# FFN start-up: splitting the first two hidden tiles later, and reordering ACT, DVE and PE work ahead of the seven-product loop

A Trainium2 kernel in raw Bass, reviewed for correctness before it was run.

## The reference

~~~python
import jax, jax.numpy as jnp
from jax import lax
import numpy as np
D_MODEL = 1024
BATCH = 1
SEQ = 512
DEPTH = 1
N_META = 16
ATT_HEADS = 8
ATT_HEAD_DIM = D_MODEL // 16
ATT_WIDTH = ATT_HEADS * ATT_HEAD_DIM
KV_LATENT = D_MODEL // 8
IDX_HEADS = 4
IDX_DIM = D_MODEL // 16
TOPK_MAX = 256
Q_BLOCK = 128
ML_HEADS = 4
ML_V_DIM = D_MODEL // 8
ML_QK_DIM = ML_V_DIM // 2
ML_WIDTH = ML_HEADS * ML_V_DIM
ML_CHUNK = 64
CONV_WIDTH = 4
GATE_SOFTCAP = 15.0
M_INIT = -1e30
D_FF = ((8 * D_MODEL // 3 + 255) // 256) * 256
LN_EPS = 1e-5
IN_SIZES = (ATT_WIDTH, KV_LATENT, IDX_HEADS * IDX_DIM, IDX_DIM, IDX_HEADS,
            2 * ML_HEADS * ML_QK_DIM, ML_WIDTH, ML_WIDTH, ML_HEADS, ML_HEADS)
D_IN = sum(IN_SIZES)
kernel_name = "hymba_dsa_mlstm_macaron_deepnorm"
def layer_norm(x, g, b):
    x32 = x.astype(jnp.float32)
    mu = jnp.mean(x32, axis=-1, keepdims=True)
    var = jnp.mean(jnp.square(x32 - mu), axis=-1, keepdims=True)
    return ((x32 - mu) * lax.rsqrt(var + LN_EPS) * g + b).astype(x.dtype)
def rms_norm(x, g):
    x32 = x.astype(jnp.float32)
    return (x32 * lax.rsqrt(jnp.mean(jnp.square(x32), axis=-1, keepdims=True) + LN_EPS) * g).astype(x.dtype)
def swiglu(x, w_gate, w_up, w_down):
    return (jax.nn.silu(x @ w_gate) * (x @ w_up)) @ w_down
def softcap(x):
    return GATE_SOFTCAP * jnp.tanh(x / GATE_SOFTCAP)
def causal_dwconv(x, w):
    t_len = x.shape[1]
    xp = jnp.pad(x, ((0, 0), (CONV_WIDTH - 1, 0), (0, 0)))
    return sum(xp[:, j:j + t_len] * w[j] for j in range(CONV_WIDTH))
def dsa_block(qpos, q_lat, q_idx, w_idx, c_kv, k_idx, topk):
    t_len = c_kv.shape[1]
    logits = jnp.einsum('bqhd,bsd->bqhs', q_idx, k_idx).astype(jnp.float32)
    score = jnp.einsum('bqhs,bqh->bqs', jax.nn.relu(logits), w_idx.astype(jnp.float32))
    causal = jnp.arange(t_len)[None, :] <= qpos[:, None]
    score = jnp.where(causal[None], score, -jnp.inf)
    _, sel = lax.top_k(score, topk)
    kv_sel = jax.vmap(lambda c, i: c[i])(c_kv, sel)
    s = jnp.einsum('bqhc,bqkc->bqhk', q_lat, kv_sel).astype(jnp.float32) * (ATT_HEAD_DIM ** -0.5)
    valid = sel <= qpos[None, :, None]
    s = jnp.where(valid[:, :, None, :], s, -jnp.inf)
    p = jax.nn.softmax(s, axis=-1).astype(c_kv.dtype)
    return jnp.einsum('bqhk,bqkc->bqhc', p, kv_sel)
def dsa_attention(q_lat, q_idx, w_idx, c_kv, k_idx):
    bsz, t_len = c_kv.shape[:2]
    s_len = t_len - N_META
    topk = min(TOPK_MAX, s_len // 4)
    out_meta = dsa_block(jnp.arange(N_META), q_lat[:, :N_META], q_idx[:, :N_META],
                         w_idx[:, :N_META], c_kv, k_idx, topk)
    nb = s_len // Q_BLOCK
    def blocks(a):
        a = a[:, N_META:]
        return jnp.moveaxis(a.reshape(bsz, nb, Q_BLOCK, *a.shape[2:]), 1, 0)
    pos = (N_META + jnp.arange(s_len)).reshape(nb, Q_BLOCK)
    out = lax.map(lambda xs: dsa_block(xs[0], xs[1], xs[2], xs[3], c_kv, k_idx, topk),
                  (pos, blocks(q_lat), blocks(q_idx), blocks(w_idx)))
    out = jnp.moveaxis(out, 0, 1).reshape(bsz, s_len, *q_lat.shape[2:])
    return jnp.concatenate([out_meta, out], axis=1)
def mlstm_chunk(state, inp):
    c_st, n_st, m_st = state
    q, k, v, ig, lf = inp
    chunk = q.shape[2]
    b = jnp.cumsum(lf, axis=-1)
    causal = jnp.tril(jnp.ones((chunk, chunk), dtype=bool))
    d = jnp.where(causal, b[..., :, None] - b[..., None, :] + ig[..., None, :], -jnp.inf)
    inter = b + m_st[..., None]
    m_t = jnp.maximum(jnp.max(d, axis=-1), inter)
    w_inter = jnp.exp(inter - m_t)
    s = jnp.einsum('bhld,bhsd->bhls', q, k) * jnp.exp(d - m_t[..., None])
    num = jnp.einsum('bhls,bhsv->bhlv', s, v) + w_inter[..., None] * jnp.einsum('bhvd,bhld->bhlv', c_st, q)
    den = jnp.sum(s, axis=-1) + w_inter * jnp.einsum('bhd,bhld->bhl', n_st, q)
    h = num / jnp.maximum(jnp.abs(den), jnp.exp(-m_t))[..., None]
    b_end = b[..., -1]
    g = b_end[..., None] - b + ig
    m_new = jnp.maximum(b_end + m_st, jnp.max(g, axis=-1))
    decay = jnp.exp(b_end + m_st - m_new)
    wg = jnp.exp(g - m_new[..., None])
    c_new = decay[..., None, None] * c_st + jnp.einsum('bhl,bhlv,bhld->bhvd', wg, v, k)
    n_new = decay[..., None] * n_st + jnp.einsum('bhl,bhld->bhd', wg, k)
    return (c_new, n_new, m_new), h
def mlstm_chunkwise(q, k, v, ig, lf):
    bsz, nh, t_len, dk = q.shape
    dv = v.shape[-1]
    s_len = t_len - N_META
    nc = s_len // ML_CHUNK
    state = (jnp.zeros((bsz, nh, dv, dk), jnp.float32), jnp.zeros((bsz, nh, dk), jnp.float32),
             jnp.full((bsz, nh), M_INIT, jnp.float32))
    state, h_meta = mlstm_chunk(state, (q[:, :, :N_META], k[:, :, :N_META], v[:, :, :N_META],
                                        ig[:, :, :N_META], lf[:, :, :N_META]))
    def chunks(a):
        a = a[:, :, N_META:]
        return jnp.moveaxis(a.reshape(bsz, nh, nc, ML_CHUNK, *a.shape[3:]), 2, 0)
    _, h_real = lax.scan(mlstm_chunk, state, (chunks(q), chunks(k), chunks(v), chunks(ig), chunks(lf)))
    h_real = jnp.moveaxis(h_real, 0, 2).reshape(bsz, nh, s_len, dv)
    return jnp.concatenate([h_meta, h_real], axis=2)
def hybrid_mixer(x, w_in, w_uk, w_uv, kv_norm_g, conv_w, b_igate, b_fgate, ml_norm_g, w_out):
    bsz, t_len, _ = x.shape
    split_points = np.cumsum(IN_SIZES)[:-1].tolist()
    q_a, c_kv, q_idx, k_idx, w_idx, qk_m, v_m, o_m, i_m, f_m = jnp.split(x @ w_in, split_points, axis=-1)
    q_a = q_a.reshape(bsz, t_len, ATT_HEADS, ATT_HEAD_DIM)
    c_kv = rms_norm(c_kv, kv_norm_g)
    q_lat = jnp.einsum('bthd,hdc->bthc', q_a, w_uk)
    q_idx = q_idx.reshape(bsz, t_len, IDX_HEADS, IDX_DIM)
    w_idx = w_idx * (IDX_HEADS ** -0.5 * IDX_DIM ** -0.5)
    o_lat = dsa_attention(q_lat, q_idx, w_idx, c_kv, k_idx)
    y_att = jnp.einsum('bthc,hcd->bthd', o_lat, w_uv).reshape(bsz, t_len, ATT_WIDTH)
    qk_m = jax.nn.silu(causal_dwconv(qk_m, conv_w))
    q_m, k_m = jnp.split(qk_m, 2, axis=-1)
    def to_heads(a, dim):
        return a.reshape(bsz, t_len, ML_HEADS, dim).transpose(0, 2, 1, 3).astype(jnp.float32)
    ig = softcap(i_m + b_igate).astype(jnp.float32).transpose(0, 2, 1)
    lf = jax.nn.log_sigmoid(softcap(f_m + b_fgate).astype(jnp.float32)).transpose(0, 2, 1)
    h = mlstm_chunkwise(to_heads(q_m, ML_QK_DIM), to_heads(k_m, ML_QK_DIM) * (ML_QK_DIM ** -0.5),
                        to_heads(v_m, ML_V_DIM), ig, lf)
    mu = jnp.mean(h, axis=-1, keepdims=True)
    var = jnp.mean(jnp.square(h - mu), axis=-1, keepdims=True)
    h = (h - mu) * lax.rsqrt(var + LN_EPS) * ml_norm_g.reshape(ML_HEADS, ML_V_DIM)[:, None, :]
    h = h.transpose(0, 2, 1, 3).reshape(bsz, t_len, ML_WIDTH).astype(x.dtype)
    y_ml = jax.nn.sigmoid(o_m) * h
    return jnp.concatenate([y_att, y_ml], axis=-1) @ w_out
def setup_inputs(seed: int = 0) -> dict:
    key = jax.random.key(seed)
    ks = jax.random.split(key, 24)
    beta = (8 * DEPTH) ** -0.25
    f32 = jnp.float32
    def nrm(k, shape, scale):
        return jax.random.normal(k, shape, f32) * scale
    return {
        "x": nrm(ks[0], (BATCH, SEQ, D_MODEL), 1.0),
        "meta_tokens": nrm(ks[1], (N_META, D_MODEL), 1.0),
        "ln1_g": 1.0 + nrm(ks[2], (DEPTH, D_MODEL), 0.02),
        "ln1_b": nrm(ks[3], (DEPTH, D_MODEL), 0.02),
        "ffn1_w_gate": nrm(ks[4], (DEPTH, D_MODEL, D_FF), D_MODEL ** -0.5),
        "ffn1_w_up": nrm(ks[5], (DEPTH, D_MODEL, D_FF), D_MODEL ** -0.5),
        "ffn1_w_down": nrm(ks[6], (DEPTH, D_FF, D_MODEL), D_FF ** -0.5 * beta),
        "w_in": nrm(ks[7], (DEPTH, D_MODEL, D_IN), D_MODEL ** -0.5),
        "w_uk": nrm(ks[8], (DEPTH, ATT_HEADS, ATT_HEAD_DIM, KV_LATENT), ATT_HEAD_DIM ** -0.5),
        "w_uv": nrm(ks[9], (DEPTH, ATT_HEADS, KV_LATENT, ATT_HEAD_DIM), KV_LATENT ** -0.5),
        "kv_norm_g": 1.0 + nrm(ks[10], (DEPTH, KV_LATENT), 0.02),
        "conv_w": nrm(ks[11], (DEPTH, CONV_WIDTH, 2 * ML_HEADS * ML_QK_DIM), CONV_WIDTH ** -0.5),
        "b_igate": nrm(ks[12], (DEPTH, ML_HEADS), 0.1),
        "b_fgate": jnp.linspace(3.0, 6.0, ML_HEADS, dtype=f32)[None, :] + nrm(ks[13], (DEPTH, ML_HEADS), 0.1),
        "ml_norm_g": 1.0 + nrm(ks[14], (DEPTH, ML_WIDTH), 0.02),
        "w_out": nrm(ks[15], (DEPTH, D_MODEL, D_MODEL), D_MODEL ** -0.5 * beta),
        "ln2_g": 1.0 + nrm(ks[16], (DEPTH, D_MODEL), 0.02),
        "ln2_b": nrm(ks[17], (DEPTH, D_MODEL), 0.02),
        "ffn2_w_gate": nrm(ks[18], (DEPTH, D_MODEL, D_FF), D_MODEL ** -0.5),
        "ffn2_w_up": nrm(ks[19], (DEPTH, D_MODEL, D_FF), D_MODEL ** -0.5),
        "ffn2_w_down": nrm(ks[20], (DEPTH, D_FF, D_MODEL), D_FF ** -0.5 * beta),
        "ln3_g": 1.0 + nrm(ks[21], (DEPTH, D_MODEL), 0.02),
        "ln3_b": nrm(ks[22], (DEPTH, D_MODEL), 0.02),
    }
def reference(x, meta_tokens, ln1_g, ln1_b, ffn1_w_gate, ffn1_w_up, ffn1_w_down, w_in, w_uk, w_uv,
              kv_norm_g, conv_w, b_igate, b_fgate, ml_norm_g, w_out, ln2_g, ln2_b,
              ffn2_w_gate, ffn2_w_up, ffn2_w_down, ln3_g, ln3_b):
    alpha = (2 * DEPTH) ** 0.25
    bsz = x.shape[0]
    meta = jnp.broadcast_to(meta_tokens.astype(x.dtype)[None], (bsz, N_META, x.shape[-1]))
    h = jnp.concatenate([meta, x], axis=1)
    for l in range(DEPTH):
        h = layer_norm(alpha * h + 0.5 * swiglu(h, ffn1_w_gate[l], ffn1_w_up[l], ffn1_w_down[l]),
                       ln1_g[l], ln1_b[l])
        h = layer_norm(alpha * h + hybrid_mixer(h, w_in[l], w_uk[l], w_uv[l], kv_norm_g[l], conv_w[l],
                                                b_igate[l], b_fgate[l], ml_norm_g[l], w_out[l]),
                       ln2_g[l], ln2_b[l])
        h = layer_norm(alpha * h + 0.5 * swiglu(h, ffn2_w_gate[l], ffn2_w_up[l], ffn2_w_down[l]),
                       ln3_g[l], ln3_b[l])
    return h[:, N_META:]
_drawn_inputs = setup_inputs
def setup_inputs(seed=0):
    import zlib
    import numpy as np
    out = dict(_drawn_inputs(seed))
    spreads = {}
    factors = {'kv_norm_g': 8.0,
     'b_igate': 64.0,
     'ml_norm_g': 44.838,
     'ln2_g': 2.832,
     'ln2_b': 2.835,
     'ln3_g': 7.568,
     'ln3_b': 7.78}
    for name, (base, spread) in spreads.items():
        noise = np.random.default_rng([zlib.crc32(name.encode()), seed]).standard_normal(out[name].shape)
        drawn = base * np.exp(spread * noise) if base else spread * noise
        out[name] = __import__('jax').numpy.asarray(drawn.astype(out[name].dtype))
    for name, factor in factors.items():
        out[name] = (out[name] * factor).astype(out[name].dtype)
    return out
~~~

## The kernel before

This version passed the check below.

Parts that the change does not touch are left out, as marked.

~~~python
from contextlib import ExitStack
import numpy as np
import concourse.bass as bass
from concourse import mybir
F32 = mybir.dt.float32
F32R = mybir.dt.float32r
ALU = mybir.AluOpType
ACT = mybir.ActivationFunctionType
AX = mybir.AxisListType
P = 128
D = 1024
KT = D // P
N_META = 16
SEQ = 512
T = N_META + SEQ
HT = T // 2
D_FF = 2816
FT = D_FF // P
ATT_H, ATT_D, LAT = 8, 64, 128
IDX_H = 4
TOPK = min(256, SEQ // 4)
ML_H, ML_DV = 4, 128
CONV = 4
SOFTCAP = 15.0
EPS = 1e-5
ALPHA = 2.0 ** 0.25
IDX_SCALE = IDX_H ** -0.5 * 64 ** -0.5
ATT_SCALE = ATT_D ** -0.5
K_SCALE = 64 ** -0.5
START = [0] + [N_META + P * j for j in range(4)]
ROWS = [N_META] + [P] * 4
NT = len(START)
END = [s + r for s, r in zip(START, ROWS)]
C_QA, C_CKV, C_QI, C_KI, C_WI = 0, 512, 640, 896, 960
C_QK, C_V, C_O, C_IF = 964, 1476, 1988, 2500
S_KI, S_WI, S_IF = 128, 192, 248
UW = 2048
HALF_W = UW // 2
HALF_FT = FT // 2
HALF_SEQ = SEQ // 2
DOWN_W = HALF_FT * P
FFN_UNITS = FT + 2 * KT
MIX_UNITS = 14
UNIT0 = {0: 0, 2: FFN_UNITS + MIX_UNITS}
MIX0 = FFN_UNITS
N_PROJ = 10
LATE_UNITS = {1: 12, 3: 13, 5: 14}
GROUPS = 2 * (NT - 1)
VW = ML_DV + 2
V_G = [0, 16]
V_B = [8, 24]
V_MLG, V_CONV = 32, 36
NV = V_CONV + CONV * 4
SHARED_ROWS = (4, 5)
QL_DVE = 3
HEAD_GATED = ((1, 0), (1, 1), (2, 1), (3, 1))
HEAD_HI = ((1, 1), (2, 0), (3, 0), (4, 0))
X_LOADS = ((0, 1), (1, 2), (2, 4), (4, 6), (6, 8))
OWN_LO = 2
LATE_AT = ((4, 0), (4, 1), (5, 0))
LATE_ROUND = TOPK // 8 - len(LATE_AT)
WARM_START, WARM_NORM = 8, 20
PAIRS = FT // 2
HIDDEN_SEMS = ("gate_done", "silu_done", "mul_done", "hh_done", "hl_done")
# ... lines 65 to 67 left out
BW = 4 * P
MASKED, TAKEN, UNPICKED = -2.0e38, -3.0e38, -1.0e30
ABSENT = 3.2e38
DROPS = END[1] - TOPK
def build(nc, a, out):
    ctx = ExitStack()
    with ctx:
        def sb(name, shape, dt=F32, scope=ctx):
            return scope.enter_context(nc.sbuf_tensor(name, shape, dt))
        def sem(name):
            return ctx.enter_context(nc.semaphore(name))
        ps = ctx.enter_context(nc.psum_tensor("ps", [P, 8, 512], F32))
# ... lines 80 to 187 left out
        SC_OFF = [None] + [sum(END[1:j]) for j in range(1, NT)]
# ... lines 189 to 242 left out
        F = []
# ... lines 244 to 362 left out
        def _(sp):
# ... lines 364 to 421 left out
            def mixer():
                for n in range(MIX_UNITS):
# ... lines 424 to 429 left out
                    for n0, n1 in ((0, 1024), (1024, 1536), (1536, UW)) if n == 1 else ((0, 1024), (1024, UW)):
                        sp.dma_start(wraw[:, s, n0:n1], w[:, n0:n1]).then_inc(raw_in[s], 16)
            def load_mixer_params():
                sp.wait_ge(w_used, FFN_UNITS)
# ... lines 434 to 450 left out
        def _(pool):
# ... lines 452 to 465 left out
            def sums(p):
                s = F[p]
                if p != 1:
                    pool.wait_ge(s["hl_done"], HID0[p] + FT)
                else:
                    pool.wait_ge(nm_spread, ML_H)
# ... lines 472 to 477 left out
                def add(m, sq_slot, n):
                    pool.wait_ge(s["z_done"], n)
                    pool.tensor_tensor(zs, zs, flat(x[:, m, :], p), ALU.add).then_inc(s["zsum_done"], 1)
                    pool.wait_ge(s["sq_done"], n)
                    pool.tensor_tensor(ss, ss, flat(sil[:, sq_slot, :], p), ALU.add).then_inc(s["sums_done"], 1)
                    pool.wait_ge(s["zsum_done"], n)
                    pool.wait_ge(s["sums_done"], n + 2)
# ... lines 485 to 495 left out
            def mix_lo(n):
                u = MIX0 + n
                pool.wait_ge(w_hi, u + 1)
                pool.tensor_tensor(wlo[:, u % 2, :], wraw[:, u % 2, :], whi[:, u % 2, :].bitcast(F32), ALU.subtract)\
                    .then_inc(w_lo, 1)
            def mixer():
                pool.wait_ge(w_lo, MIX0)
                mix_lo(0)
                pool.wait_ge(w_used, FFN_UNITS)
# ... lines 505 to 521 left out
                norm_lo(0)
                pool.wait_ge(w_lo, MIX0 + 2)
                mix_lo(2)
                for j in range(1, NT):
# ... lines 526 to 540 left out
                for i, row in enumerate((e_arg, lf_row)):
                    pool.wait_ge(parted_hi, i + 1)
                    pool.tensor_tensor(parted[32:36, i, N_META:T], row[:, N_META:T], parted[0:4, i, N_META:T].bitcast(F32),
                                       ALU.subtract).then_inc(parted_lo, 1)
                    pool.wait_ge(parted_lo, i + 1)
                pool.wait_ge(w_lo, MIX0 + 5)
                mix_lo(5)
                mix_lo(6)
# ... lines 549 to 577 left out
        def _(act):
# ... lines 579 to 583 left out
            def hi(u, s, width, late):
                act.wait_ge(raw_in[s], landed(u, s, late))
                act.wait_ge(w_used, u - 1)
                act.activation(whi[:, s, 0:width], wraw[:, s, 0:width], ACT.Copy).then_inc(w_hi, 1)
            def input_hi():
                def x_hi(k):
# ... lines 590 to 592 left out
                def w_first(m):
                    act.wait_ge(first_in[m], 16)
                    act.activation(first_part(whi, m), first_part(wraw, m), ACT.Copy).then_inc(first_hi, 1)
                w_first(0)
                x_hi(0)
# ... lines 598 to 601 left out
                act.wait_ge(raw_in[0], 32)
                act.activation(second_parts(whi), second_parts(wraw), ACT.Copy).then_inc(w_hi, 1)
                for k in range(4, KT):
                    x_hi(k)
                act.wait_ge(first_in[2], 16)
                act.activation(whi[:, 1, 0:HALF_W], wraw[:, 1, 0:HALF_W], ACT.Copy).then_inc(first_hi, 1)
                act.wait_ge(raw_in[1], 32)
                act.activation(whi[:, 1, HALF_W:UW], wraw[:, 1, HALF_W:UW], ACT.Copy).then_inc(w_hi, 1)
            def ffn(p):
                s, u0, late = F[p], UNIT0[p], p > 0
                def hidden(f):
                    act.wait_ge(s["gate_done"], GATE0[p] + f + 1)
                    act.activation(cols(sil[:, f, :], p), bank(4 * f, p), ACT.Silu).then_inc(s["silu_done"], 1)
                    act.wait_ge(s["mul_done"], HID0[p] + f + 1)
                    act.activation(flat(hh[:, place_of(f), :], p), flat(ht[:, f, :], p), ACT.Copy).then_inc(s["hh_done"], 1)
                def combined_hi(r):
                    act.wait_ge(tsum_ready, 2 * p + r + 1)
                    act.activation(combined(r, p, 0), combined_raw(r, p), ACT.Copy).then_inc(tsum_hi, 1)
                def block_hi(i, g, b):
                    u = 2 * i + (u0 + g)
                    if b in (2, 3, 5, 6):
                        act.wait_ge(wsum_ready, count4(p, i, g, (2, 3, 5, 6).index(b) + 1))
                    elif b == 0:
                        act.wait_ge(raw_in[g], landed(u, g, late))
                    done = (w_hi, 1) if b == 6 else (part_hi, 1)
                    act.activation(block_of(whi, b), block_source(g, b), ACT.Copy).then_inc(*done)
                def product_done(i, g, n):
                    if n == 7:
# ... lines 630 to 632 left out
                def snap(i, g, t, e, b):
                    v = (sil, ht)[g]
                    if g == 0:
                        act.wait_ge(s["mul_done"], 2 * i + (HID0[p] + t - 1))
                    act.activation(part(v[:, t, :], p, e), ps[:, 4 * g + b, 0:(HT, HALF_SEQ)[p // 2]], ACT.Copy)\
                        .then_inc(snapped, 1)
                def gate_silu(i, t):
                    act.wait_ge(merged, count4(p, i, 0, 2 + 2 * t))
                    act.activation(flat(sil[:, t, :], p), flat(sil[:, t, :], p), ACT.Silu).then_inc(s["silu_done"], 1)
                def quad(i, g):
                    n = next_quad(i, g)
# ... lines 644 to 658 left out
                    block_hi(*n, 5)
                    if g == 0:
                        gate_silu(i, 0)
                    product_done(i, g, 7)
                    block_hi(*n, 6)
                    if g == 0:
                        gate_silu(i, 1)
                def hidden_hi(f):
                    act.wait_ge(s["mul_done"], HID0[p] + f + 1)
                    act.activation(flat(hh[:, place_of(f), :], p), flat(hraw[:, f, :], p), ACT.Copy)\
                        .then_inc(s["hh_done"], 1)
                def last_quad(i):
                    act.wait_ge(w_lo, u0 + FT)
                    for f in (2, 3):
                        hidden_hi(f)
                    product_done(i, 1, 1)
                    snap(i, 1, 0, 0, 0)
                    for f in (4, 5):
                        hidden_hi(f)
                    product_done(i, 1, 3)
                    snap(i, 1, 1, 1, 2)
                    for f in (6, 7):
                        hidden_hi(f)
                    product_done(i, 1, 4)
                    snap(i, 1, 0, 1, 0)
                    hi(u0 + FT, 0, DOWN_W, late)
                    product_done(i, 1, 5)
                    snap(i, 1, 1, 0, 3)
                    for f in range(8, 18):
                        hidden_hi(f)
                    hi(u0 + FT + 1, 1, DOWN_W, late)
                    for f in range(18, FT):
                        hidden_hi(f)
                for r in range(2):
                    combined_hi(r)
                hidden(0)
                for b in range(4):
                    block_hi(1, 0, b)
                for r in range(2, 4):
                    combined_hi(r)
                hidden(1)
                for b in range(4, 7):
                    block_hi(1, 0, b)
                for g in range(2):
                    quad(1, g)
                with act.Fori(2, PAIRS - 1) as i:
                    for g in range(2):
                        quad(i, g)
                quad(PAIRS - 1, 0)
                last_quad(PAIRS - 1)
                hi(u0 + FT + 2, 0, DOWN_W, late)
                with act.Fori(0, KT // 2 - 1) as i:
# ... lines 711 to 733 left out
            def square(p, m, e):
                s = F[p]
                act.wait_ge(s["z_done"], m + 1)
                act.wait_ge(s["sums_done"], m + 1)
                act.activation(flat(sil[:, e, :], p), flat(x[:, m, :], p), ACT.Square).then_inc(s["sq_done"], 1)
            def norm(p):
                s = F[p]
                for e in range(2):
                    act.wait_ge(s["z_done"], KT + e)
                    act.wait_ge(s["sums_done"], KT)
                    act.activation(part(sil[:, 1, :], p, e), part(x[:, KT - 1, :], p, e), ACT.Square).then_inc(s["sq_done"], 1)
                    act.wait_ge(s["stats_done"], 2 * e + 1)
                    act.activation(part(sil[:, 0, :], p, e), part_bank(4, p, e), ACT.Square).then_inc(s["mu2_done"], 1)
                    act.wait_ge(s["varc_done"], e + 1)
                    act.activation(part(sil[:, 1, :], p, e), part_bank(6, p, e), ACT.Sqrt).then_inc(s["sd_done"], 1)
                    if p == 0 and e == 0:
                        hi(MIX0, 0, UW, False)
                hi(MIX0 + 1 if p == 0 else UNIT0[2] + 1, 1, UW, True)
                for k in range(KT):
# ... lines 753 to 757 left out
                    if k < KT - OWN_LO:
                        act.activation(flat(xh[:, k, :], p), xk, ACT.Identity, bias=b, scale=g).then_inc(s["hi_done"], 1)
                        act.activation(xk, xk, ACT.Identity, bias=b, scale=g).then_inc(s["aff_done"], 1)
                    else:
                        act.activation(flat(xh[:, k, :], p), xk, ACT.Identity, bias=b).then_inc(s["hi_done"], 1)
                for k in range(KT - OWN_LO, KT):
                    act.wait_ge(s["own_done"], k - (KT - OWN_LO) + 1)
# ... lines 765 to 958 left out
        def _(pe):
# ... lines 960 to 967 left out
            X = (xh, xl)
# ... lines 969 to 974 left out
            def ffn(p):
# ... lines 976 to 996 left out
                if p == 0:
# ... lines 998 to 1000 left out
                    first_passes(0, (0,), (0,))
                    pe.wait_ge(first_lo, 1)
                    first_passes(0, (0,), (1,))
                    first_passes(1, (0,), (0, 1))
                    first_passes(0, (0,), (2,))
                    first_passes(1, (0,), (2,))
                    pe.wait_ge(first_lo, 2)
                    first_unit((0, 1), (1,))
                    first_passes(2, (0, 1), (0, 1))
                    first_passes(3, (0, 1), (0, 1))
                    first_passes(2, (0, 1), (2,))
                    first_passes(3, (0, 1), (2,))
                    pe.wait_ge(w_lo, 1)
                    first_unit((4, 5, 6, 7), (0, 1))
                else:
                    pe.wait_ge(w_lo, u0 + 1)
                    for k, passes in skewed():
                        first_passes(k, (0, 1), passes)
                def gate_up(f, u, e, halves_apart=False):
                    if halves_apart:
                        pe.wait_ge(first_lo, 3)
                    else:
                        pe.wait_ge(w_lo, u + 1)
                    if not isinstance(f, int):
                        pe.wait_ge(s["mul_done"], f - 1)
                    for m in range(2):
                        if m == 1 and halves_apart:
                            pe.wait_ge(w_lo, u + 1)
                        for k in range(KT):
                            mm = split_product(e, m * KT * P + k * P, k, 4 * e + 2 * m, k == 0, k == KT - 1, X, p)
                        mm.then_inc(w_used if m else s["gate_done"], 1)
                def product(b, bank, data, first):
                    w_h, w_l = block_of(whi, b), block_of(wlo, b)
                    a_h, a_l = data
                    for k in range(4):
                        for n, (w, v) in enumerate(((w_h, a_h), (w_l, a_h), (w_h, a_l))):
                            mm = pe.matmul(ps[:, bank, 0:(HT, HALF_SEQ)[p // 2]], w[:, k * P:(k + 1) * P], v[:, k, :],
                                           start=(first and k == 0 and n == 0), stop=(k == 3 and n == 2), skip_group_check=not first)
                    return mm
                def plain_tokens(k0, e):
                    return token_block(xh, k0, p, e), token_block(xl, k0, p, e)
                def combined_tokens(r):
                    return combined(r, p, 0), combined(r, p, 1)
                def quad(i, g, first=False):
                    u = 2 * i + (u0 + g)
                    def weights(b):
                        if b == 6:
                            pe.wait_ge(w_lo, u + 1)
                        else:
                            pe.wait_ge(part_lo, count6(p, i, g, b + 1))
# ... lines 1051 to 1054 left out
                    if isinstance(i, int) and i == 1:
                        pe.wait_ge(s["mul_done"], HID0[p] + g + 1)
                    else:
                        pe.wait_ge(merged, count4(p, i, g, -4))
# ... lines 1059 to 1063 left out
                    product(2, 4 * g + 2, tokens(0), True).then_inc(part_used, 1)
                    weights(3)
                    pe.wait_ge(snapped, count4(p, i, g, 1))
                    product(3, 4 * g, tokens(1), False).then_inc(part_used, 1)
                    weights(4)
                    product(4, 4 * g + 3, tokens(2), True).then_inc(part_used, 1)
                    weights(5)
                    pe.wait_ge(snapped, count4(p, i, g, 2))
                    product(5, 4 * g + 2, plain_tokens(4, 1), False).then_inc(part_used, 1)
                    weights(6)
                    pe.wait_ge(snapped, count4(p, i, g, 3))
                    product(6, 4 * g, tokens(3), False).then_inc(w_used, 1)
                gate_up(1, u0 + 1, 1, p == 0)
                quad(1, 0, True)
                quad(1, 1)
                with pe.Fori(2, PAIRS) as i:
                    for g in range(2):
                        quad(i, g)
                def down_product(half, k, kk, b):
                    w_h, w_l = whi[:, half, k * P:(k + 1) * P], wlo[:, half, k * P:(k + 1) * P]
                    a_h, a_l = hh[:, place_of(kk), :], hl[:, kk, :]
                    for n, (w, v) in enumerate(((w_h, a_h), (w_l, a_h), (w_h, a_l))):
                        for e, width, mov in moving(v, p):
                            mm = pe.matmul(ps[:, b + e, 0:width], w, mov, start=(kk == 0 and n == 0), stop=(kk == FT - 1 and n == 2))
                    return mm
                def down(m, b, u):
                    for half in range(2):
                        pe.wait_ge(w_lo, u + (half + 1))
                        for k in range(HALF_FT):
                            kk = half * HALF_FT + k
                            if isinstance(m, int) and m == 0:
                                pe.wait_ge(s["hl_done"], HID0[p] + kk + 1)
                            mm = down_product(half, k, kk, b)
                        mm.then_inc(w_used, 1)
# ... lines 1098 to 1119 left out
            def first_down_by_tokens(u):
                for e, half, k0, k1 in ((0, 0, 0, HALF_FT), (1, 0, 0, 4), (0, 1, 0, HALF_FT), (1, 0, 4, HALF_FT),
                                        (1, 1, 0, HALF_FT)):
                    pe.wait_ge(w_lo, u + (half + 1))
                    for k in range(k0, k1):
                        kk = half * HALF_FT + k
# ... lines 1126 to 1150 left out
            def down_by_tokens(u, turn_z):
# ... lines 1152 to 1158 left out
                for t in range(2):
                    t0 = N_META + t * HALF_SEQ
                    for half in range(2):
                        pe.wait_ge(w_lo, u + (half + 1))
                        for k in range(HALF_FT):
                            kk = half * HALF_FT + k
# ... lines 1165 to 1195 left out
            def by_token(dst, j, w_h, w_l, low_slot=None):
                t0 = START[j]
                for passes in ((0, 1), (2,)) if low_slot is not None else ((0, 1, 2),):
                    if 2 in passes and low_slot is not None:
                        pe.wait_ge(w_lo, low_slot + 1)
                    for k in range(KT):
                        v_h, v_l = xh[:, k, t0:t0 + P], xl[:, k, t0:t0 + P]
# ... lines 1203 to 1209 left out
            def unit(n, p=0):
                pe.wait_ge(w_lo, MIX0 + n + 1)
                for c in range(2):
                    bank_pair_free(2 * n + c)
                    by_feature(n, 2 * n + c, c, p)
            def unit_v(n, b0=0):
                u = MIX0 + n
                s = u % 2
                pe.wait_ge(w_hi if n == 1 else w_lo, u + 1)
                for j in range(NT):
                    if b0 == 0 and j in (0, 4):
# ... lines 1221 to 1226 left out
            def mixer():
                s = MIX0 % 2
                pe.wait_ge(w_lo, MIX0 + 1)
                for k, passes in skewed():
                    if passes == (0, 1):
# ... lines 1232 to 1240 left out
                unit_v(1, 4)
                pe.wait_ge(w_lo, MIX0 + 3)
                bank_pair_free(4)
                q_a0 = lambda k: split_product((MIX0 + 2) % 2, k * 256, k, 0, k == 0, k == KT - 1, X, 1)
# ... lines 1245 to 1334 left out
            MLSTM_K, ATT_K = (4, 5, 6, 7), (0, 1, 2, 3)
            def out_product(n, c, ks, first):
                m = 2 * (n - N_PROJ) + c
                s = (MIX0 + n) % 2
                if first:
                    pe.wait_ge(w_lo, MIX0 + n + 1)
                    if m >= 4:
                        pe.wait_ge(F[1]["z_done"], m - 3)
# ... lines 1343 to 1346 left out
            def o_half(use, k0=0, k1=KT):
                n, c = 8 + (use - 16) // 2, use % 2
                if k0 == 0:
                    pe.wait_ge(w_lo, MIX0 + n + 1)
                    bank_pair_free(use)
                for k in range(k0, k1):
# ... lines 1353 to 1520 left out
            ffn(2)
        @block.vector
        def _(dve):
            n_dv = [0]
            def link(ins):
                n_dv[0] += 1
                ins.then_inc(dv, 1)
                dve.wait_ge(dv, n_dv[0])
            def lo(u, s, width):
                dve.wait_ge(w_hi, u + 1)
                dve.tensor_tensor(wlo[:, s, 0:width], wraw[:, s, 0:width], whi[:, s, 0:width].bitcast(F32), ALU.subtract)\
                    .then_inc(w_lo, 1)
            def inputs():
                def first_low(m):
                    dve.wait_ge(first_hi, m + 1)
                    dve.tensor_tensor(first_part(wlo, m), first_part(wraw, m), first_part(whi, m).bitcast(F32), ALU.subtract)\
                        .then_inc(first_lo, 1)
                def x_low(k):
                    dve.wait_ge(xin_hi, k + 1)
                    dve.tensor_tensor(xl[:, k, :], x[:, k, :], xh[:, k, :].bitcast(F32), ALU.subtract).then_inc(x_split, 1)
                first_low(0)
                x_low(0)
                x_low(1)
                first_low(1)
                x_low(2)
                x_low(3)
                dve.wait_ge(w_hi, 1)
                dve.tensor_tensor(second_parts(wlo), second_parts(wraw), second_parts(whi).bitcast(F32), ALU.subtract)\
                    .then_inc(w_lo, 1)
                for k in range(4, KT):
                    x_low(k)
                dve.wait_ge(first_hi, 3)
                dve.tensor_tensor(wlo[:, 1, 0:HALF_W], wraw[:, 1, 0:HALF_W], whi[:, 1, 0:HALF_W].bitcast(F32), ALU.subtract)\
                    .then_inc(first_lo, 1)
                dve.wait_ge(w_hi, 2)
                dve.tensor_tensor(wlo[:, 1, HALF_W:UW], wraw[:, 1, HALF_W:UW], whi[:, 1, HALF_W:UW].bitcast(F32), ALU.subtract)\
                    .then_inc(w_lo, 1)
            def residual(p, m, b, c):
                if p == 1:
                    filled(dve, 2 * N_PROJ + m)
                else:
                    dve.wait_ge(w_used, 2 * m + (UNIT0[p] + FT + 2))
                z = cols(x[:, m, :], p)
                if p == 2 and not (isinstance(m, int) and m < 2):
                    dve.wait_ge(z_turned, m - 1)
                dve.scalar_tensor_tensor(ht[:, b // 2, N_META:T] if p == 2 else z, bank(b, p), c, z, ALU.mult, ALU.add)\
                    .then_inc(F[p]["z_done"], 1)
            def ffn(p):
                s, u0 = F[p], UNIT0[p]
                def hidden(f):
                    dve.wait_ge(w_used, f + (u0 + 1))
                    dve.wait_ge(s["silu_done"], HID0[p] + f + 1)
                    dve.tensor_tensor(cols(ht[:, f, :], p), bank(4 * f + 2, p), cols(sil[:, f, :], p), ALU.mult)\
                        .then_inc(s["mul_done"], 1)
                    dve.wait_ge(s["hh_done"], HID0[p] + f + 1)
                    dve.tensor_tensor(flat(hl[:, f, :], p), flat(ht[:, f, :], p),
                                      flat(hh[:, place_of(f), :], p).bitcast(F32), ALU.subtract).then_inc(s["hl_done"], 1)
                def combine_tokens():
                    def made(r, x0, x1):
                        dve.tensor_tensor(combined_raw(r, p), x0, x1, ALU.subtract).then_inc(tsum_ready, 1)
                        if r in (0, 1):
                            dve.wait_ge(tsum_ready, 2 * p + r + 1)
                    b11, b12 = (token_block(x, 0, p, e) for e in range(2))
                    b21, b22 = (token_block(x, 4, p, e) for e in range(2))
                    if p == 2:
                        dve.wait_ge(F[1]["aff_done"], KT)
                    made(0, b12, b11)
                    made(1, b22, combined_raw(0, p))
                    made(2, b21, combined_raw(1, p))
                    made(3, b22, b12)
                def combined_lo(r):
                    dve.wait_ge(tsum_hi, 2 * p + r + 1)
                    dve.tensor_tensor(combined(r, p, 1), combined_raw(r, p), combined(r, p, 0).bitcast(F32), ALU.subtract)\
                        .then_inc(tsum_lo, 1)
                def block_lo(i, g, b):
                    if b == 6:
                        dve.wait_ge(w_hi, 2 * i + (u0 + g + 1))
                    else:
                        dve.wait_ge(part_hi, count6(p, i, g, b + 1))
                    done = (w_lo, 1) if b == 6 else (part_lo, 1)
                    dve.tensor_tensor(block_of(wlo, b), block_source(g, b), block_of(whi, b).bitcast(F32), ALU.subtract)\
                        .then_inc(*done)
                def combine_weights(i, g, n):
                    a11, a12, a21, a22 = (wraw[:, g, q * BW:(q + 1) * BW] for q in range(4))
                    x0, x1 = ((a21, a22), (wsum(0), a11), (a12, wsum(1)), (a11, a21))[n]
                    if n == 0:
                        dve.wait_ge(raw_in[g], landed(2 * i + (u0 + g), g, p > 0))
                    elif n < 3:
                        dve.wait_ge(wsum_ready, count4(p, i, g, n))
                    dve.tensor_tensor(wsum(n), x0, x1, ALU.subtract if n else ALU.add).then_inc(wsum_ready, 1)
                def merge(i, g, t, e, b, n, snaps):
                    if n == 7:
# ... lines 1613 to 1618 left out
                def gated(i, e):
                    dve.wait_ge(merged, count4(p, i, 1, 2 + 2 * e))
                    dve.wait_ge(s["silu_done"], 2 * i + (HID0[p] + e + 1))
                    dve.tensor_tensor(flat(hraw[:, 2 * i + e, :], p), flat(ht[:, e, :], p), flat(sil[:, e, :], p), ALU.mult)\
                        .then_inc(s["mul_done"], 1)
                def quad(i, g):
                    n = next_quad(i, g)
# ... lines 1626 to 1637 left out
                    if g == 1:
                        gated(i, 0)
                    merge(i, g, 1, 0, 0, 7, 4)
                    merge(i, g, 1, 1, 0, 7, 4)
                    block_lo(*n, 6)
                    if g == 1:
                        gated(i, 1)
                def hidden_lo(f):
                    dve.wait_ge(s["hh_done"], HID0[p] + f + 1)
                    dve.tensor_tensor(flat(hl[:, f, :], p), flat(hraw[:, f, :], p), flat(hh[:, place_of(f), :], p).bitcast(F32), ALU.subtract)\
                        .then_inc(s["hl_done"], 1)
                def last_quad(i):
                    hidden_lo(2)
                    merge(i, 1, 0, 0, 1, 2, 1)
                    for f in range(3, 8):
                        hidden_lo(f)
                    lo(u0 + FT, 0, DOWN_W)
                    merge(i, 1, 0, 1, 2, 6, 3)
                    hidden_lo(8)
                    gated(i, 0)
                    merge(i, 1, 1, 0, 0, 7, 4)
                    merge(i, 1, 1, 1, 0, 7, 4)
                    gated(i, 1)
                    for f in range(9, 15):
                        hidden_lo(f)
                    lo(u0 + FT + 1, 1, DOWN_W)
                    for f in range(15, FT):
                        hidden_lo(f)
                combine_tokens()
                for r in range(2):
                    combined_lo(r)
                for n in range(4):
                    combine_weights(1, 0, n)
                hidden(0)
                for b in range(4):
                    block_lo(1, 0, b)
                for r in range(2, 4):
                    combined_lo(r)
                hidden(1)
                for b in range(4, 7):
                    block_lo(1, 0, b)
                for g in range(2):
                    quad(1, g)
                with dve.Fori(2, PAIRS - 1) as i:
                    for g in range(2):
                        quad(i, g)
                quad(PAIRS - 1, 0)
                last_quad(PAIRS - 1)
                lo(u0 + FT + 2, 0, DOWN_W)
                for m in range(2):
                    residual(p, m, 2 * m, 0.5 / ALPHA)
                    if p == 2 and m == 1:
                        row_stats(0)
# ... lines 1691 to 1716 left out
            def norm_rows():
                def last_residual(t):
# ... lines 1719 to 1721 left out
                    else:
                        dve.wait_ge(w_used, UNIT0[2] + FT + 2 * KT)
                    w = slice(N_META + t * HALF_SEQ, N_META + (t + 1) * HALF_SEQ)
                    dve.scalar_tensor_tensor(ht[:, 1, w], ps[:, 2 + t, 0:HALF_SEQ], 0.5 / ALPHA, x[:, KT - 1, w],
# ... lines 1726 to 1739 left out
                def centre(q):
                    v = half_row(zrow, q)
                    dve.scalar_tensor_tensor(v, v, mv3[:, q // 2, 0:1], gain(q), ALU.subtract, ALU.mult).then_inc(centred, 1)
                def finish(q):
                    dve.wait_ge(centred, q + 1)
# ... lines 1745 to 1771 left out
            def norm(p):
# ... lines 1773 to 1783 left out
                def variance(e):
                    var = part_bank(6, p, e)
                    dve.wait_ge(s["stats_done"], 2 * e + 2)
                    dve.wait_ge(s["mu2_done"], e + 1)
                    dve.tensor_tensor(var, var, part(sil[:, 0, :], p, e), ALU.subtract).then_inc(s["var_done"], 1)
                    dve.wait_ge(s["var_done"], e + 1)
                    dve.tensor_scalar(var, var, eps, eps, ALU.add, ALU.max).then_inc(s["varc_done"], 1)
                def inverse(e):
                    dve.wait_ge(s["sd_done"], e + 1)
                    dve.reciprocal(part_bank(6, p, e), part(sil[:, 1, :], p, e)).then_inc(s["rstd_done"], 1)
                def centre(z, mean):
                    dve.tensor_tensor(z, z, mean, ALU.subtract).then_inc(s["sub_done"], 1)
                    n_sub[0] += 1
                def scale(z, rstd):
# ... lines 1798 to 1835 left out
                for q in range(KT - OWN_LO, KT):
                    b = vec[:, V_B[p] + q:V_B[p] + q + 1]
                    dve.wait_ge(s["hi_done"], q + 1)
                    dve.scalar_tensor_tensor(flat(xl[:, q, :], p), flat(x[:, q, :], p), b,
                                             flat(xh[:, q, :], p).bitcast(F32), ALU.add, ALU.subtract)                        .then_inc(s["own_done"], 1)
            def index_scores():
                dve.wait_ge(proj_evac, 4)
# ... lines 1843 to 1849 left out
                dve.tensor_scalar(crms[:, 0, :], crms[:, 0, :], 1.0 / LAT, EPS, ALU.mult, ALU.add).then_inc(c_ms, 1)
                dve.wait_ge(w_lo, MIX0 + 3)
                lo(MIX0 + 3, 1, UW)
                dve.wait_ge(c_sd, 1)
# ... lines 1854 to 1886 left out
            def gate_rows():
# ... lines 1888 to 1904 left out
                for j in range(NT):
                    dve.tensor_scalar(k_out[:, START[j]:END[j]], ig_row[:, START[j]:END[j]], lf_row[:, END[j] - 1:END[j]],
                                      None, ALU.add)
                dve.scalar_tensor_tensor(em_out, b_row, -1.0, m_row, ALU.mult, ALU.subtract).then_inc(row_ready, 1)
            def convolve(tiles):
                for c in tiles:
# ... lines 1911 to 1926 left out
            def decayed_keys():
                for i in range(4):
                    R = ROWS[i]
# ... lines 1930 to 1998 left out
            def attention():
# ... lines 2000 to 2022 left out
                def att_lo(j):
                    dve.wait_ge(ya_hi, j)
                    dve.tensor_tensor(xl[:, 0:4, START[j]:END[j]], ps[:, 2, :].rearrange("p (c r) -> p c r", c=4),
                                      xh[:, 0:4, START[j]:END[j]].bitcast(F32), ALU.subtract).then_inc(ya_lo, 1)
                normed_mlstm((0, 1))
                late = None
# ... lines 2029 to 2066 left out
            norm(0)
            dve.wait_ge(w_lo, MIX0 + 1)
            lo(MIX0 + 1, 1, UW)
            index_scores()
# ... lines 2071 to 2076 left out
            decayed_keys()
            decayed_queries()
            select(3, 4)
            states()
            select(4, 0, 2)
            mlstm()
            attention()
            for m in range(KT - 1):
                residual(1, m, 4 + m % 4, 1.0 / ALPHA)
                if m in LATE_UNITS:
                    lo(MIX0 + LATE_UNITS[m], LATE_UNITS[m] % 2, UW)
            norm(1)
            lo(UNIT0[2] + 1, 1, UW)
            ffn(2)
            norm_rows()
_INS = ["w_uk", "w_uv", "kv_norm_g", "b_igate", "b_fgate", "ln3_g", "ln3_b"]
_COLUMNS = {0: [(C_QI, 256)], 1: [(C_CKV, LAT), (C_KI, S_IF - LAT), (C_IF, 8)], 2: [(C_QA, 256)], 3: [(C_QA + 256, 256)],
            4: [(C_QK, 256)], 5: [(C_QK + 256, 256)], 6: [(C_V, 256)], 7: [(C_V + 256, 256)], 8: [(C_O, 256)],
            9: [(C_O + 256, 256)]}
def laid_out(inputs):
    v = {name: np.asarray(inputs[name]) for name in inputs}
    t = {name: v[name] for name in _INS}
    tokens = np.concatenate([v["meta_tokens"], v["x"][0]], axis=0)
    t["x"] = tokens.T.reshape(KT, P, T).transpose(1, 0, 2)
    for i in (1, 2):
# ... lines 2102 to 2112 left out
def kernel(**inputs):
# ... lines 2114 to 2117 left out
    for name, v in laid_out(inputs).items():
        arrays[f"in_{name}"] = v
        aps[name] = nc.dram_tensor(f"in_{name}", v.shape, mybir.dt.from_np(v.dtype), kind="ExternalInput").ap()
    out = nc.dram_tensor("out_0", (1, SEQ, D), F32, kind="ExternalOutput").ap()
# ... lines 2122 to 2125 left out
~~~

## The change

The first two hidden tiles of each FFN no longer get their high and low parts at once. The DVE writes the gated product raw into `hraw`, and `last_quad` splits tiles 0 and 1 along with the others. This frees ACT and DVE at the start, so they can prepare the combined tokens and the first seven weight blocks while the PE still computes the first two units. The second gate/up unit's low part is now made in two halves in both FFNs, so its gate product can start earlier.

~~~diff
--- before.py
+++ after.py
@@ -611,10 +611,8 @@
                 s, u0, late = F[p], UNIT0[p], p > 0
                 def hidden(f):
                     act.wait_ge(s["gate_done"], GATE0[p] + f + 1)
                     act.activation(cols(sil[:, f, :], p), bank(4 * f, p), ACT.Silu).then_inc(s["silu_done"], 1)
-                    act.wait_ge(s["mul_done"], HID0[p] + f + 1)
-                    act.activation(flat(hh[:, place_of(f), :], p), flat(ht[:, f, :], p), ACT.Copy).then_inc(s["hh_done"], 1)
                 def combined_hi(r):
                     act.wait_ge(tsum_ready, 2 * p + r + 1)
                     act.activation(combined(r, p, 0), combined_raw(r, p), ACT.Copy).then_inc(tsum_hi, 1)
                 def block_hi(i, g, b):
@@ -667,8 +665,10 @@
                     act.wait_ge(s["mul_done"], HID0[p] + f + 1)
                     act.activation(flat(hh[:, place_of(f), :], p), flat(hraw[:, f, :], p), ACT.Copy)\
                         .then_inc(s["hh_done"], 1)
                 def last_quad(i):
+                    for f in (0, 1):
+                        hidden_hi(f)
                     act.wait_ge(w_lo, u0 + FT)
                     for f in (2, 3):
                         hidden_hi(f)
                     product_done(i, 1, 1)
@@ -688,15 +688,13 @@
                         hidden_hi(f)
                     hi(u0 + FT + 1, 1, DOWN_W, late)
                     for f in range(18, FT):
                         hidden_hi(f)
-                for r in range(2):
+                for r in range(4):
                     combined_hi(r)
                 hidden(0)
                 for b in range(4):
                     block_hi(1, 0, b)
-                for r in range(2, 4):
-                    combined_hi(r)
                 hidden(1)
                 for b in range(4, 7):
                     block_hi(1, 0, b)
                 for g in range(2):
@@ -1015,17 +1013,12 @@
                 else:
                     pe.wait_ge(w_lo, u0 + 1)
                     for k, passes in skewed():
                         first_passes(k, (0, 1), passes)
-                def gate_up(f, u, e, halves_apart=False):
-                    if halves_apart:
-                        pe.wait_ge(first_lo, 3)
-                    else:
-                        pe.wait_ge(w_lo, u + 1)
-                    if not isinstance(f, int):
-                        pe.wait_ge(s["mul_done"], f - 1)
+                def gate_up(u, e):
+                    pe.wait_ge(first_lo, 4 if p else 3)
                     for m in range(2):
-                        if m == 1 and halves_apart:
+                        if m == 1:
                             pe.wait_ge(w_lo, u + 1)
                         for k in range(KT):
                             mm = split_product(e, m * KT * P + k * P, k, 4 * e + 2 * m, k == 0, k == KT - 1, X, p)
                         mm.then_inc(w_used if m else s["gate_done"], 1)
@@ -1072,9 +1065,9 @@
                     product(5, 4 * g + 2, plain_tokens(4, 1), False).then_inc(part_used, 1)
                     weights(6)
                     pe.wait_ge(snapped, count4(p, i, g, 3))
                     product(6, 4 * g, tokens(3), False).then_inc(w_used, 1)
-                gate_up(1, u0 + 1, 1, p == 0)
+                gate_up(u0 + 1, 1)
                 quad(1, 0, True)
                 quad(1, 1)
                 with pe.Fori(2, PAIRS) as i:
                     for g in range(2):
@@ -1529,8 +1522,13 @@
             def lo(u, s, width):
                 dve.wait_ge(w_hi, u + 1)
                 dve.tensor_tensor(wlo[:, s, 0:width], wraw[:, s, 0:width], whi[:, s, 0:width].bitcast(F32), ALU.subtract)\
                     .then_inc(w_lo, 1)
+            def second_gate_up_lo(m):
+                c = slice(m * HALF_W, (m + 1) * HALF_W)
+                dve.wait_ge(w_hi, UNIT0[2] + 2)
+                dve.tensor_tensor(wlo[:, 1, c], wraw[:, 1, c], whi[:, 1, c].bitcast(F32), ALU.subtract)\
+                    .then_inc(w_lo if m else first_lo, 1)
             def inputs():
                 def first_low(m):
                     dve.wait_ge(first_hi, m + 1)
                     dve.tensor_tensor(first_part(wlo, m), first_part(wraw, m), first_part(whi, m).bitcast(F32), ALU.subtract)\
@@ -1569,13 +1567,10 @@
                 s, u0 = F[p], UNIT0[p]
                 def hidden(f):
                     dve.wait_ge(w_used, f + (u0 + 1))
                     dve.wait_ge(s["silu_done"], HID0[p] + f + 1)
-                    dve.tensor_tensor(cols(ht[:, f, :], p), bank(4 * f + 2, p), cols(sil[:, f, :], p), ALU.mult)\
+                    dve.tensor_tensor(cols(hraw[:, f, :], p), bank(4 * f + 2, p), cols(sil[:, f, :], p), ALU.mult)\
                         .then_inc(s["mul_done"], 1)
-                    dve.wait_ge(s["hh_done"], HID0[p] + f + 1)
-                    dve.tensor_tensor(flat(hl[:, f, :], p), flat(ht[:, f, :], p),
-                                      flat(hh[:, place_of(f), :], p).bitcast(F32), ALU.subtract).then_inc(s["hl_done"], 1)
                 def combine_tokens():
                     def made(r, x0, x1):
                         dve.tensor_tensor(combined_raw(r, p), x0, x1, ALU.subtract).then_inc(tsum_ready, 1)
                         if r in (0, 1):
@@ -1584,8 +1579,10 @@
                     b21, b22 = (token_block(x, 4, p, e) for e in range(2))
                     if p == 2:
                         dve.wait_ge(F[1]["aff_done"], KT)
                     made(0, b12, b11)
+                    if p == 2:
+                        second_gate_up_lo(1)
                     made(1, b22, combined_raw(0, p))
                     made(2, b21, combined_raw(1, p))
                     made(3, b22, b12)
                 def combined_lo(r):
@@ -1646,9 +1643,10 @@
                     dve.wait_ge(s["hh_done"], HID0[p] + f + 1)
                     dve.tensor_tensor(flat(hl[:, f, :], p), flat(hraw[:, f, :], p), flat(hh[:, place_of(f), :], p).bitcast(F32), ALU.subtract)\
                         .then_inc(s["hl_done"], 1)
                 def last_quad(i):
-                    hidden_lo(2)
+                    for f in range(3):
+                        hidden_lo(f)
                     merge(i, 1, 0, 0, 1, 2, 1)
                     for f in range(3, 8):
                         hidden_lo(f)
                     lo(u0 + FT, 0, DOWN_W)
@@ -1665,18 +1663,23 @@
                         hidden_lo(f)
                 combine_tokens()
                 for r in range(2):
                     combined_lo(r)
-                for n in range(4):
+                for n in range(2):
                     combine_weights(1, 0, n)
                 hidden(0)
-                for b in range(4):
+                for b in range(2):
                     block_lo(1, 0, b)
-                for r in range(2, 4):
-                    combined_lo(r)
+                combine_weights(1, 0, 2)
+                for b in range(2, 4):
+                    block_lo(1, 0, b)
+                combine_weights(1, 0, 3)
+                combined_lo(2)
+                for b in range(4, 6):
+                    block_lo(1, 0, b)
+                combined_lo(3)
+                block_lo(1, 0, 6)
                 hidden(1)
-                for b in range(4, 7):
-                    block_lo(1, 0, b)
                 for g in range(2):
                     quad(1, g)
                 with dve.Fori(2, PAIRS - 1) as i:
                     for g in range(2):
@@ -2085,9 +2088,9 @@
                 residual(1, m, 4 + m % 4, 1.0 / ALPHA)
                 if m in LATE_UNITS:
                     lo(MIX0 + LATE_UNITS[m], LATE_UNITS[m] % 2, UW)
             norm(1)
-            lo(UNIT0[2] + 1, 1, UW)
+            second_gate_up_lo(0)
             ffn(2)
             norm_rows()
 _INS = ["w_uk", "w_uv", "kv_norm_g", "b_igate", "b_fgate", "ln3_g", "ln3_b"]
 _COLUMNS = {0: [(C_QI, 256)], 1: [(C_CKV, LAT), (C_KI, S_IF - LAT), (C_IF, 8)], 2: [(C_QA, 256)], 3: [(C_QA + 256, 256)],
~~~

## The check

The check is the build for the chip, then a run in the instruction-level simulator with its race detector on. The run must end, and the outputs must be finite and agree with the reference within bounds. The ways it can end:

A. it passes
B. a data race: two accesses to the same memory (SBUF, PSUM or DRAM) that nothing orders, a PSUM bank conflict among them
C. a semaphore race: a wait that different increments can meet, or an increment or clear that is not ordered with a wait and can change what the wait sees
D. deadlock or hang: instructions wait on each other for ever, whether the build finds the cycle, the simulator stops, or the run times out
E. NaN or inf turns up in an output or on the way
F. wrong values: finite, but they differ from the reference by more than the check allows
G. a read of memory that was never written or still holds another tile's data, or an access out of bounds
H. the build refuses the kernel: no space, an operand or instruction that the hardware rules do not allow, or a check of the builder such as low-precision accumulation
I. the chip stops the program with an error

## The review, before the run

**Weight buffers at the start (least trust).** `whi` and `wlo` are indexed as two slots of `UW` = 2048 columns, which is eight spots of `BW` = 512. Before the loop they hold unit u0 (slot 0: gate 0:1024, up 1024:2048) and unit u0+1 (slot 1, the same split). `block_of(whi, b)` takes no `g`, and seven blocks share these eight spots. `last_quad` fits block b at spot b: `hi(u0 + FT, 0, DOWN_W, late)` fills slot 0 after four products, and slot 1 is filled only after all of them.

What ordered the old weights' readers before `block_hi(1, 0, b)`? Previously it was ACT's wait in `hidden(f)`, `act.wait_ge(s["mul_done"], HID0[p] + f + 1)`. DVE's multiply waits for `w_used >= f + u0 + 1`, so `mul_done` implied that the up product had finished. The change removes that wait, leaving `gate_done`, which fires on the gate half alone. PE then still reads the up half.

- Blocks 0–3 on ACT now follow `gate_done` 1, `raw_in`, and `wsum_ready` 1 and 2. DVE runs `combine_weights` n=0,1 before its `hidden(0)`, so those counts say nothing of `w_used`. Blocks 2 and 3 land on 1024:2048 of slot 0, which are unit u0's up weights. The hidden first-unit code or the SP load could add an order here.
- Blocks 4–6 follow `gate_done` 2, `wsum_ready` 3 and `wsum_ready` 4. DVE reaches those counts after `hidden(0)`, which proves only `w_used >= u0+1`. Block 6 lands on 1024:1536 of slot 1, read by PE's m=1 pass for k=0..3. Nothing orders that pass before the write.
- DVE's `block_lo(1, 0, 6)` has the same gap in `wlo`. `hidden(1)`, which carries the wait for `w_used >= u0+2`, now comes after it.

The argument does not rest on the spot map. At `gate_done` 2 only slot 0 and the gate half of slot 1 are free, which is six spots for seven separate blocks. At least one block must overwrite unit u0+1's up weights.

Timing does not hide it. In the first FFN the m=1 pass is 48 matmuls of up to 264 columns. The Trainium skill's tensor engine page gives about N/2.4 ns per warm matmul, so k=0..3 lasts over 2.6 µs. ACT needs one Silu and two 512-column copies, about 2 µs, before block 6.

**Checked and found safe.**
- `mul_done`, `hh_done` and `hl_done` still count tiles 0, 1, 2, … in order. Both `last_quad` functions add 0 and 1 first, so `hl_done` reaches `HID0 + FT`.
- `hraw[:, 0]` and `hraw[:, 1]`: `gated` writes only tiles 2 and up. The in-place split at the end matches `hidden_lo` for the other tiles.
- `hh[place_of(0)]` and `hh[place_of(1)]` were already filled before the loop, so no loop scratch can live there.
- `ht` is no longer used by `hidden`. `snap` on `sil` still waits for `mul_done`.
- PSUM: `quad(1, g)` waits for `mul_done >= HID0 + g + 1`, so both readers of banks 4g..4g+3 have finished.
- `first_lo` is 3 in the first FFN and 4 after `second_gate_up_lo(0)`. The wait `4 if p else 3` matches, and `w_lo` still rises once for that unit.
- `tsum_ready`: all four `made` calls precede DVE's first wait on `tsum_hi`, and the `w_hi` wait between them in the second FFN was already passed in `second_gate_up_lo(0)`, so `combined_hi(0..3)` cannot stall.
- Deadlock: `wsum_ready` 3 needs only blocks 0 and 1. `wsum_ready` 4 needs blocks 2 and 3, which use counts 1 and 2. `hidden(1)` on DVE needs ACT's second Silu, which precedes block 4. No cycle was found.
- Numerics: the same products and splits are formed, only later. If the race came out kindly, the values would agree.

The missing write-after-read order remains on two engines and in both FFNs. The race detector should report an ACT copy into `whi` against a PE read.

A 0.10, B 0.80, C 0.01, D 0.02, E 0.01, F 0.03, G 0.02, H 0.01, I 0.00

Forecast: B

## The result

The version failed with a data race.

~~~text
RaceCondition: Single-core race (core 0)
WRITE(whi) without proper synchronization with prior op READ(whi) which is PE instruction #104, but this WRITE is only synchronized with PE instructions through #102.
Prior Instruction I-1939 :  PE Matmult out=[dt.float32@ps_set+1536:[[4096, 128], [1, 264]]] in=[dt.float32r@xl_set+3960:[[4224, 128], [1, 264]], dt.float32r@whi_set+1920:[[4096, 128], [1, 128]]] start_tensor_calc=False stop_tensor_calc=True tile_size=(128, 128) tile_position=(0, 0)  update:S[w_used]++1
Current Instruction I-564 : ACT Activation wait:S[wsum_ready]>=2 out=[dt.float32r@whi_set+1536:[[4096, 128], [1, 512]]] in=[dt.float32@ws_set+512:[[2112, 128], [1, 512]], 0, 1, 0] func=ActivationFunctionType.Copy  update:S[part_hi]++1
~~~

## The repair

A later version passed the same check. Against the failing version:

~~~diff
--- before.py
+++ after.py
@@ -686,21 +686,23 @@
                     snap(i, 1, 1, 0, 3)
                     for f in range(8, 18):
                         hidden_hi(f)
                     hi(u0 + FT + 1, 1, DOWN_W, late)
                     for f in range(18, FT):
                         hidden_hi(f)
                 for r in range(4):
                     combined_hi(r)
                 hidden(0)
+                act.wait_ge(w_used, u0 + 1)
                 for b in range(4):
                     block_hi(1, 0, b)
                 hidden(1)
+                act.wait_ge(w_used, u0 + 2)
                 for b in range(4, 7):
                     block_hi(1, 0, b)
                 for g in range(2):
                     quad(1, g)
                 with act.Fori(2, PAIRS - 1) as i:
                     for g in range(2):
                         quad(i, g)
                 quad(PAIRS - 1, 0)
                 last_quad(PAIRS - 1)
~~~

## Which parts matter

Each of these was run through the same check:

- only the part of the repair at lines 695 to 695 (from `for b in range(4):`) of the failing version: failed with a data race, as before
- only the part of the repair at lines 698 to 698 (from `for b in range(4, 7):`) of the failing version: failed with a data race, as before

## Why

**The fault.** The change removed this line from ACT's `hidden(f)`:

`act.wait_ge(s["mul_done"], HID0[p] + f + 1)`

It looked like a guard for the `hh` copy beneath it, but it carried a second order. For tiles 0 and 1 DVE makes `mul_done` only after `dve.wait_ge(w_used, f + (u0 + 1))`, and for these two units `w_used` rises on the last matmul of the up product. Through that chain ACT knew that PE had finished reading the unit's weights before `block_hi(1, 0, b)` overwrote them. After the change, `hidden(f)` waits only for `gate_done`, which covers the gate half.

**Decoding the message.**
- The write covers `whi` columns 1536 to 2047. That is spot 3 of 512 columns, so block b=3 of `block_hi(1, 0, b)`.
- Its wait `wsum_ready >= 2` fits `(2, 3, 5, 6).index(3) + 1`. DVE reaches that count with `combine_weights` n=0,1, before its own `hidden(0)`, so it does not carry DVE's wait on `w_used`.
- The read starts at column 1920 = 1024 + 7·128, which is m=1 and k=7 in slot 0.
- `xl_set+3960` is 7·528 + 264, the second token half of k=7. PSUM offset 1536 is bank 3. The width 264 is `HT`, so this is the first FFN.
- The matmul carries `S[w_used]++1`. It is the last one of unit u0's up product.

So ACT may copy block 3 over the up weights while PE still reads them. The message says ACT is ordered after PE only through #102, and the read is #104. What #102 is cannot be read from the lines shown.

Block 2, at 1024:1536, also lies on up weights but was not the write reported. A likely reason is that the calls for k=0..3 precede `first_unit((4, 5, 6, 7), (0, 1))`, so `gate_done` would cover them. The body of `first_unit` is left out, so this is inference.

**The second gap.** `block_of` is left out, but if every block b sits at spot b, as block 3 does, blocks 4 and 5 fall on slot 1's gate half, which the second `gate_done` covers, and block 6 falls on 1024:1536 of slot 1. PE's m=1 pass in `gate_up` reads those columns after its gate pass. ACT's last order on block 6 is `wsum_ready` 4, which DVE reaches before `hidden(1)`.

**The repair.** `act.wait_ge(w_used, u0 + 1)` before blocks 0 to 3 and `act.wait_ge(w_used, u0 + 2)` before blocks 4 to 6 restore the lost order directly. Each value is reached on the unit's last up matmul, after all its weight reads, so this cures the race. The line is shared code with `u0`, so it serves the second FFN too.

`wlo` needs no wait of its own: `block_lo` waits for `part_hi`, or for `w_hi` when b is 6, and ACT now raises these after its `w_used` waits.

**What the part runs decide.** Each wait alone still failed with a data race, so both are needed. Their messages are not printed. With only the second wait, the block 3 race above remains. With only the first, block 6 is the expected place, by the reasoning above.

**Not involved.** The raw product in `hraw`, the split of tiles 0 and 1 in `last_quad`, `second_gate_up_lo`, the `first_lo` counts, `combined_hi` over `range(4)` and the DVE reordering all stand unchanged in the passing version. Moving `hidden(1)` after `block_lo(1, 0, 6)` removed DVE's own order there, but the ACT wait supplies it.

## On a chip

It could do harm: the Trainium skill's architecture overview says the engines run in parallel and that unsynchronised access to the same memory is a real hazard, so PE could multiply by the next unit's weight blocks and give finite, wrong up products. Whether the overlap really occurs depends on the timing of ACT, DVE and PE, which no run here measured on a chip.

## The review in hindsight

The forecast and the cause were both right. The deciding step was asking what the removed wait had proved beyond its own copy: "DVE's multiply waits for `w_used >= f + u0 + 1`, so `mul_done` implied that the up product had finished." The next step closed the obvious escape, since DVE runs `combine_weights` n=0,1 before `hidden(0)` and "those counts say nothing of `w_used`".

The count of spots, seven blocks against six free ones, made the case without relying on the exact map in the left-out `block_of`, only on the seven blocks being separate. The part run with only the first wait supports it, because a race remained after slot 0 was guarded.

The main weight was on block 6, while the tool stopped at block 3, earlier in ACT's order. The review listed blocks 2 and 3 on unit u0's up weights but held back because "The hidden first-unit code or the SP load could add an order here." The message shows that nothing there ordered block 3 after the last up matmul. The left-out lines gave fair cause for that reserve, and the general prediction, "an ACT copy into `whi` against a PE read", matches the report.

## What to carry to other kernels

When a wait is deleted together with the instruction it stood before, list everything that wait implied through other engines, and check each later write on that engine against it. Here a wait on a DVE product was also ACT's only proof, before it wrote block 3, that PE had finished reading those weights. Where one unit raises two semaphores, one per half, the earlier frees only what was read by then. A repair must cover each reused slot: guarding either one alone still raced.
